# A change to a kernel

A Trainium2 kernel in Tile for eight cores. Each change is traced through the code before it is run; then its result is given, and at the end why.

## The inputs

From the reference program:

~~~python
D_MODEL = 1024
BATCH = 1
SEQ = 512
DEPTH = 2
GRID_W = 64
CTX_LEN = 256
HEAD_DIM = 64
NORM_EPS = 1e-6
NA_HEADS = 8
NA_WIN_ROWS = 8
NA_WIN_COLS = 16
NA_W = NA_HEADS * HEAD_DIM
SW_HEADS = 8
SW_KV_HEADS = 2
SW_WINDOW = 128
SW_BLOCK = 128
SW_QW = SW_HEADS * HEAD_DIM
SW_KVW = SW_KV_HEADS * HEAD_DIM
ROPE_THETA = 10000.0
ROPE_FREQS = HEAD_DIM // 4
CONV_WIDTH = 512
CONV_K = 3
D_FF = -(-8 * D_MODEL // (3 * 256)) * 256
N_BRANCHES = 3
IN_SPLITS = (NA_W, NA_W, NA_W, SW_QW, SW_KVW, SW_KVW, CONV_WIDTH, CONV_WIDTH, CONV_WIDTH, N_BRANCHES * D_MODEL)
N_IN = sum(IN_SPLITS)
kernel_name = "hybrid_dit_natten_swa_shortconv"
_drawn_inputs = setup_float32
def setup_float32(seed: int = 0) -> dict:
    key = jax.random.key(0)
    ks = jax.random.split(key, 20)
    f32 = jnp.float32
    def nrm(k, shape, scale):
        return jax.random.normal(k, shape, f32) * scale
    return {
        "x": nrm(ks[0], (BATCH, SEQ, D_MODEL), 1.0),
        "c": nrm(ks[1], (BATCH, D_MODEL), 1.0),
        "ctx": nrm(ks[2], (BATCH, CTX_LEN, D_MODEL), 1.0),
        "c_ctx": nrm(ks[3], (D_MODEL,), 1.0),
        "w_ada": nrm(ks[4], (DEPTH, D_MODEL, 6 * D_MODEL), 0.5 * D_MODEL ** -0.5),
        "b_ada": nrm(ks[5], (DEPTH, 6 * D_MODEL), 0.02),
        "norm1_g": 1.0 + nrm(ks[6], (DEPTH, D_MODEL), 0.02),
        "norm2_g": 1.0 + nrm(ks[7], (DEPTH, D_MODEL), 0.02),
        "w_in": nrm(ks[8], (DEPTH, D_MODEL, N_IN), D_MODEL ** -0.5),
        "b_gate": nrm(ks[9], (DEPTH, N_BRANCHES * D_MODEL), 0.02),
        "na_rpb": nrm(ks[10], (DEPTH, NA_HEADS, 2 * NA_WIN_ROWS - 1, 2 * NA_WIN_COLS - 1), 0.1),
        "sw_sink": nrm(ks[11], (DEPTH, SW_HEADS), 1.0),
        "conv_w": nrm(ks[12], (DEPTH, CONV_K, CONV_WIDTH), CONV_K ** -0.5),
        "w_br_a": nrm(ks[13], (DEPTH, NA_W, D_MODEL), NA_W ** -0.5),
        "w_br_b": nrm(ks[14], (DEPTH, SW_QW, D_MODEL), SW_QW ** -0.5),
        "w_br_c": nrm(ks[15], (DEPTH, CONV_WIDTH, D_MODEL), CONV_WIDTH ** -0.5),
        "w_o": nrm(ks[16], (DEPTH, D_MODEL, D_MODEL), D_MODEL ** -0.5),
        "w_ffn_up": nrm(ks[17], (DEPTH, D_MODEL, 2 * D_FF), D_MODEL ** -0.5),
        "w_ffn_down": nrm(ks[18], (DEPTH, D_FF, D_MODEL), D_FF ** -0.5),
        "final_norm_g": 1.0 + nrm(ks[19], (D_MODEL,), 0.02),
    }
def setup_float32(seed=0):
    import zlib
    import numpy as np
    out = dict(_drawn_inputs(seed))
    spreads = {}
    factors = {'norm1_g': 5.477,
     'norm2_g': 26.578,
     'b_gate': 8.0,
     'na_rpb': 64.0,
     'sw_sink': 8.0,
     'final_norm_g': 7.929}
    for name, (base, spread) in spreads.items():
        noise = np.random.default_rng([zlib.crc32(name.encode()), seed]).standard_normal(out[name].shape)
        drawn = base * np.exp(spread * noise) if base else spread * noise
        out[name] = __import__('jax').numpy.asarray(drawn.astype(out[name].dtype))
    for name, factor in factors.items():
        out[name] = (out[name] * factor).astype(out[name].dtype)
    return out
def setup_inputs():
    return {k: jnp.asarray(v).astype(jnp.bfloat16) for k, v in setup_float32(0).items()}
~~~

## The kernel

This version passes the check below. Parts that the changes do not touch are left out, as marked.

~~~python
from concourse import mybir
import concourse.bass as bass
import numpy as np
import ml_dtypes
ALU = mybir.AluOpType
ACTF = mybir.ActivationFunctionType
AXL = mybir.AxisListType
BF = mybir.dt.bfloat16
F32 = mybir.dt.float32
AX = ("core_a", "core_b", "hbm")
NEG = -1.0e30
def input_shard_spec():
    return {
        "na_rpb": (None, AX, None, None),
        "sw_sink": (None, AX),
        "conv_w": (None, None, AX),
    }
def _constants():
    ident = np.eye(128, dtype=np.float32)
    perm = np.zeros((128, 128), np.float32)
    for d in range(32):
        perm[64 + 32 + d, 64 + d] = -1.0
# ... lines 23 to 57 left out
def kernel(tc, ins, outs):
# ... lines 59 to 63 left out
    scr = nc.dram_tensor("rpb_pad", [2, 512], BF)
    toe = nc.dram_tensor("rpb_toe", [6, 16, 15, 32], BF)
    toe2 = nc.dram_tensor("rpb_rows", [6, 16, 8, 256], BF)
    from contextlib import ExitStack
    with ExitStack() as es:
# ... lines 69 to 75 left out
        def ps1(dt=F32):
            return pp.tile([128, 512] if dt == F32 else [128, 1024], dt, name="pb1", tag="pb1")
        def ps2():
            return pp2.tile([128, 1024], F32, name="pb2", tag="pb2")
        SYNC = mybir.DependencyInfo(mybir.DependencyClass.Sync, mybir.DependencyReason.DATA)
        def hold(dma, on):
            if on is not None:
                tc.add_manual_dep(dma.ins, on.ins.name, SYNC, reason="keep the DMA queues free for an exchange")
        flow = []
        def bulk(dma, on=None):
            hold(dma, on)
            if len(flow) >= 3:
                hold(dma, flow[-3])
            flow.append(dma)
        pid = nc.sync.partition_id()
        sy, ac = nc.sync, nc.scalar
        ksm = cp.tile([128, 384], BF, name="ksm")
        prc = cp.tile([16, 128], BF, name="prc")
        prm1 = cp.tile([128, 128], BF, name="prm1")
        prm2 = cp.tile([20, 128], BF, name="prm2")
        xall = wp.tile([128, 6, 1024], BF, name="xall", tag="wab")
        xin = [xall[:, i, :] for i in range(6)]
        epst = cp.tile([128, 1], F32, name="epst")
# ... lines 99 to 104 left out
        W = [dict(), dict()]
        def load_ada(l, part, on=None):
            wa = ins["w_ada"][l].rearrange("(k p) n -> p k n", p=128)
            if part == 0:
                t = wp.tile([128, 8, 256], BF, name="wadaA", tag="wadaA")
                bulk(sy.dma_start(out=t[:], in_=wa[:, :, 0:2048][:, :, bass.ds(pid * 256, 256)]), on)
            else:
                t = wp.tile([128, 8, 512], BF, name="wadaB", tag="wadaB")
                bulk(sy.dma_start(out=t[:], in_=wa[:, :, 2048:6144][:, :, bass.ds(pid * 512, 512)]), on)
            W[l]["ada%d" % part] = t
        def load_qkv(l, on=None):
            w = ins["w_in"][l].rearrange("(k p) n -> p k n", p=128)
            t = wp.tile([128, 8, 9, 64], BF, name="wqkv", tag="wqkv")
            def seg(i, lo, hi, off):
                (bulk if l else hold)(sy.dma_start(out=t[:, :, i, :], in_=w[:, :, lo:hi][:, :, bass.ds(off, 64)]), on)
            seg(0, 0, 512, pid * 64)
            seg(1, 1536, 2048, pid * 64)
# ... lines 122 to 129 left out
        def load_gate(l, on=None):
            w = ins["w_in"][l].rearrange("(k p) n -> p k n", p=128)
            t = wp.tile([128, 8, 3, 128], BF, name="wgate", tag="wgate")
            for j in range(3):
                bulk(sy.dma_start(out=t[:, :, j, :], in_=w[:, :, 3840 + 1024 * j:4864 + 1024 * j][:, :, bass.ds(pid * 128, 128)]), on)
            W[l]["gate"] = t
        def load_br(l, on=None):
            u = wp.tile([128, 8, 512], BF, name="wc", tag="wc")
            wc = ins["w_br_c"][l].rearrange("(r p) n -> p r n", p=64)
            bulk(sy.dma_start(out=u[0:64], in_=wc[:, :, 0:512]), on)
            bulk(sy.dma_start(out=u[64:128], in_=wc[:, :, 512:1024]), on)
            t = wp.tile([128, 8, 1024], BF, name="wab", tag="wab")
            wa = ins["w_br_a"][l].rearrange("(r p) n -> p r n", p=64)
            wb = ins["w_br_b"][l].rearrange("(r p) n -> p r n", p=64)
            for i in range(2):
                bulk(sy.dma_start(out=t[0:64, 4 * i:4 * i + 4], in_=wa[:, 4 * i:4 * i + 4]), on)
                bulk(sy.dma_start(out=t[64:128, 4 * i:4 * i + 4], in_=wb[:, 4 * i:4 * i + 4]), on)
            W[l]["ab"], W[l]["c"] = t, u
        def load_wo(l, on=None):
            t = wp.tile([128, 8, 1024], BF, name="wo", tag="wo")
            wv = ins["w_o"][l].rearrange("(k p) n -> p k n", p=128)
            for i in range(4):
                bulk(sy.dma_start(out=t[:, 2 * i:2 * i + 2], in_=wv[:, 2 * i:2 * i + 2]), on)
            W[l]["o"] = t
        def load_up(l, on=None):
            t = wp.tile([128, 8, 2, 352], BF, name="wup", tag="wup")
            wv = ins["w_ffn_up"][l].rearrange("(k p) n -> p k n", p=128)
            for i in range(2):
                bulk(sy.dma_start(out=t[:, :, i, :], in_=wv[:, :, 2816 * i:2816 * (i + 1)][:, :, bass.ds(pid * 352, 352)]), on)
            W[l]["up"] = t
        def load_down(l, on=None):
            t = wp.tile([128, 3, 1024], BF, name="wdn", tag="wdn")
            for j in range(3):
                n = 128 if j < 2 else 96
                bulk(sy.dma_start(out=t[0:n, j, :], in_=ins["w_ffn_down"][l][bass.ds(pid * 352 + 128 * j, n), :]), on)
            W[l]["down"] = t
        load_ada(0, 0)
        for i in range(4):
# ... lines 168 to 174 left out
        ones = cp.tile([128, 128], BF, name="ones")
        nc.vector.memset(ones[:], 1.0)
        prT = cp.tile([128, 164], F32, name="prT")
        PF, PBG, PCV, PC = 128, 136, 142, 148
# ... lines 179 to 181 left out
        dummy = cp.tile([1, 1], F32, name="dummy")
        def table(f):
            nc.scalar.activation(dummy[:], epst[0:1, 0:1], f)
        table(ACTF.Exp)
        cth = cp.tile([128, 16], F32, name="cth")
        nc.scalar.activation(cth[:], prT[:, PC:PC + 16], ACTF.Tanh, scale=0.5)
        csf = cp.tile([128, 16], F32, name="csf")
        nc.vector.scalar_tensor_tensor(out=csf[:], in0=cth[:], scalar=1.0, in1=prT[:, PC:PC + 16], op0=ALU.add, op1=ALU.mult)
        csb = cp.tile([128, 8, 2], BF, name="csb")
        nc.vector.tensor_scalar(out=csb[:].rearrange("p k v -> p v k"), in0=csf[:].rearrange("p (v k) -> p v k", v=2),
                                scalar1=0.5, scalar2=None, op0=ALU.mult)
        KNA = cp.tile([128, 768], BF, name="KNA")
        KSW = cp.tile([128, 768], BF, name="KSW")
        U = cp.tile([128, 772], BF, name="U")
        QSW = cp.tile([128, 768], BF, name="QSW")
# ... lines 197 to 202 left out
        def stream(nm, v, T):
            s = Stream()
            s.nm, s.v, s.T, s.N, s.c0, s.u0 = nm, v, T, 8 * T, (0, 512)[v], (1, 515)[v]
            s.H = cp.tile([128, 8, 8, T], BF, name="H" + nm)
            s.G = cp.tile([128, 8, 3, T], BF, name="G" + nm)
            s.C = cp.tile([128, 8, T], BF, name="C" + nm)
            s.AB = cp.tile([128, 8, T], BF, name="AB" + nm)
            s.np, s.mp = (4, 2) if v == 0 else (2, 4)
            s.DR = [cp.tile([128, 8, s.mp, T], BF, name="DR%s%d" % (nm, j)) for j in range(s.np)]
            s.xT = cp.tile([128, 8, T], F32, name="xT" + nm)
            s.H0 = s.H[:].rearrange("p r k t -> p (r k t)").rearrange("p (k n) -> p k n", k=8)
            return s
        X, C = stream("x", 0, 64), stream("c", 1, 32)
        X.pieces, C.pieces = ((0, 2), (2, 3), (5, 3)), ((0, 8),)
        def half(i):
            s = Stream()
            s.nm, s.v, s.T, s.N, s.np, s.mp, s.pieces = "cx"[i], 0, 32, 256, 2, 4, X.pieces
            sl = slice(32 * i, 32 * i + 32)
            s.H, s.xT = X.H[:, :, :, sl], X.xT[:, :, sl]
            s.DR = [X.DR[2 * i + j][:].rearrange("p r m t -> p (r m t)").rearrange("p (r m t) -> p r m t", r=8, m=4) for j in range(2)]
            return s
        HALF = [half(0), half(1)]
        mat = [cp.tile([128, 8, 4], F32, name="ma%d" % l) for l in range(2)]
        mbt = [cp.tile([128, 8, 8], F32, name="mb%d" % l) for l in range(2)]
        oall = X.H[:].rearrange("p r k t -> p (r k t)").rearrange("p (r n) -> p r n", r=8)
        shared = [t[:] for s in (X, C) for t in [s.H, s.G, s.C, s.AB] + s.DR] + [t[:] for t in mat + mbt]
        cc = es.enter_context(tc.collective(replica_groups=G8, shared_outs=shared, sems=48))
        semi = [0]
        def xchg(dst, src, **kw):
            sm = cc.sems[semi[0]]
            semi[0] += 1
            inc = cc.remote_dma_broadcast_einops(dst, src, remote_sem=sm, **kw)
            cc.wait_inc(sm, inc, acquire=[dst])
        MOD = [dict(), dict()]
        K = {}
        def bc(ap, n, t):
            return ap.to_broadcast([128, n, t])
        def ada_mm(l, part):
            nb = 2 if part == 0 else 4
            w = W[l]["ada%d" % part]
            ps = ps1()
            for mm in range(nb):
                for k in range(8):
                    nc.tensor.matmul(ps[:, 2 * mm:2 * mm + 2], lhsT=w[:, k, 128 * mm:128 * mm + 128], rhs=csb[:, k, :],
                                     start=(k == 0), stop=(k == 7))
            t = sp.tile([128, 2 * nb], F32, name="mods_s%d%d" % (l, part), bufs=1)
            nc.vector.tensor_copy(out=t[:], in_=ps[:, 0:2 * nb])
            xchg((mat if part == 0 else mbt)[l][:], t[:], repeat="R p f -> S p R f")
        def ada_fin(l, part):
            d = (mat if part == 0 else mbt)[l][:]
            n = 16 if part == 0 else 32
            md = cp.tile([128, n, 2], F32, name="mod%d_%d" % (l, part))
            c0 = 48 * l + 16 * part
            nc.vector.tensor_tensor(out=md[:], in0=d.rearrange("p r (m v) -> p (r m) v", v=2),
                                    in1=prT[:, c0:c0 + n].unsqueeze(2).to_broadcast([128, n, 2]), op=ALU.add)
            m = MOD[l]
            def scale(sc, goff, name):
                t = cp.tile([128, 8, 2], F32, name=name)
                nc.vector.scalar_tensor_tensor(out=t[:], in0=sc, scalar=1.0,
                                               in1=prT[:, goff:goff + 8].unsqueeze(2).to_broadcast([128, 8, 2]),
                                               op0=ALU.add, op1=ALU.mult)
                return t
            if part == 0:
                m["sh1"] = md[:, 0:8, :]
                m["s1"] = scale(md[:, 8:16, :], 96 + 8 * l, "s1_%d" % l)
            else:
                nc.vector.tensor_scalar(out=md[:, 0:8, :], in0=md[:, 0:8, :], scalar1=0.5, scalar2=None, op0=ALU.mult)
                m["g1"], m["sh2"], m["g2"] = md[:, 0:8, :], md[:, 8:16, :], md[:, 24:32, :]
                m["s2"] = scale(md[:, 16:24, :], 112 + 8 * l, "s2_%d" % l)
        ss0 = cp.tile([128, 6], F32, name="ss0")
        sd0 = cp.tile([128, 6], F32, name="sd0")
        rs0 = cp.tile([128, 6], F32, name="rs0")
        dg0 = cp.tile([128, 6, 128], BF, name="dg0")
        wps = ps1()
        def heat0(n):
            for _ in range(n):
                nc.tensor.matmul(wps[:, 0:384], lhsT=ident, rhs=ksm[:], start=True, stop=True)
        def sq(i):
            if i in (1, 3):
                j1 = tp.tile([128, 1024], BF, name="junk", tag="t1", bufs=1)
                nc.vector.scalar_tensor_tensor(out=j1[:], in0=xin[i], scalar=1.0, in1=xin[i], op0=ALU.mult, op1=ALU.mult,
                                               accum_out=ss0[:, i:i + 1])
            else:
                j2 = tp.tile([128, 1024], BF, name="junk2", tag="t2", bufs=1)
                nc.scalar.activation(j2[:], xin[i], ACTF.Square, accum_out=ss0[:, i:i + 1])
        def rs_diag(a, b):
            nc.scalar.activation(sd0[:, a:b], ss0[:, a:b], ACTF.Sqrt, scale=1.0 / 1024, bias=epst[:])
            nc.vector.reciprocal(rs0[:, a:b], sd0[:, a:b])
            for q in range(a, b):
                nc.vector.tensor_scalar(out=dg0[:, q, :], in0=ident, scalar1=rs0[:, q:q + 1], scalar2=None, op0=ALU.mult)
# ... lines 293 to 304 left out
        nc.vector.tensor_copy(out=prT[:, 0:128], in_=t_ps[:, 0:128])
        ada_fin(0, 0)
        def late_loads():
            scr_ap, toe_ap = scr[:, :], toe[:, :, :, :]
            offs = (0, -8, -16)
            xown = tp.tile([96, 1024], BF, name="xown", tag="xown", bufs=1)
            kbg = cp.tile([128, 768 + 256 + 1024], BF, name="kbg")
            zt = cp.tile([2, 512], BF, name="zt")
            sinkb = cp.tile([128, 2], BF, name="sinkb")
# ... lines 314 to 323 left out
            t = wp.tile([128, 8, 3, 128], BF, name="wgate", tag="wgate")
            W[0]["gate"] = t
            w = ins["w_in"][0].rearrange("(k p) n -> p k n", p=128)
            def gl(j):
                sy.dma_start(out=t[:, :, j, :], in_=w[:, :, 3840 + 1024 * j:4864 + 1024 * j][:, :, bass.ds(pid * 128, 128)])
# ... lines 329 to 331 left out
            def toe1(l):
                for i in range(3):
                    sy.dma_start(out=toe[3 * l + i].rearrange("i a j -> a i j"),
                                 in_=bass.AP(tensor=scr_ap.tensor, offset=l * 512 + 16 + 15 + offs[i], ap=[[31, 15], [-1, 16], [1, 32]]))
            def toe_2(l):
                for i in range(3):
                    idx = 3 * l + i
                    sy.dma_start(out=toe2[idx], in_=bass.AP(tensor=toe_ap.tensor, offset=idx * 7680 + 7 * 32, ap=[[480, 16], [-32, 8], [1, 256]]))
            def raw_(l):
                rr = []
                for i in range(3):
                    raw = tp.tile([128, 8, 32], BF, name="rpbraw%d%d" % (l, i), tag="rpbraw%d%d" % (l, i), bufs=1)
                    sy.dma_start(out=raw[:].rearrange("p k j -> p (k j)"), in_=toe2[3 * l + i].rearrange("c r j -> (c r) j"))
                    rr.append(raw)
                K["rr%d" % l] = rr
            toe1(0)
# ... lines 348 to 363 left out
        def nab_make(l):
            row = []
            for i in range(3):
                bt = cp.tile([128, 256], BF, name="nab%d" % i, tag="nab%d" % i)
                nc.gpsimd.tensor_tensor(
                    out=bt[:].rearrange("p (g c k) -> p g k c", g=4, k=8),
                    in0=K["rr%d" % l][i][:].rearrange("p k (g c) -> p g k c", g=4),
                    in1=K["mna"][i].rearrange("p (g c k) -> p g k c", g=4, k=8), op=ALU.add)
                row.append(bt)
            K["nab%d" % l] = row
        hbg = cp.tile([128, 6], F32, name="hbg")
        convd = cp.tile([128, 6, 128], BF, name="convd")
        def warm(n, rhs):
            p = ps1()
            w = rhs.shape[-1]
            for _ in range(n):
                nc.tensor.matmul(p[:, 0:w], lhsT=ident, rhs=rhs, start=True, stop=True)
        def add_gated(s, acc, a, n, gate):
            if isinstance(acc, list):
# ... lines 383 to 386 left out
            if n != 4 or s.T != 64:
                sl = slice(a, a + n)
                t = tp.tile([128, 8, s.T], F32, name="rt", tag="rt" + s.nm, bufs=1)
                nc.vector.tensor_tensor(out=t[:, sl], in0=acc[:, 0:n * s.T].rearrange("p (m t) -> p m t", m=n),
# ... lines 391 to 396 left out
        def resid(s, st, acc, a, n, gate, sc, vsq=False):
            T, sl = s.T, slice(a, a + n)
            if a == 0:
                st["xs"] = tp.tile([128, 8, T], BF, name="xsq", tag="xsq" + s.nm, bufs=1)
                st["xn"] = tp.tile([128, 8, T], F32, name="xn", tag="xn" + s.nm, bufs=1)
            add_gated(s, acc, a, n, gate)
            if vsq:
                nc.vector.tensor_tensor(out=st["xs"][:, sl], in0=s.xT[:, sl], in1=s.xT[:, sl], op=ALU.mult)
            else:
                nc.scalar.activation(st["xs"][:, sl], s.xT[:, sl], ACTF.Square)
            if a + n == 8:
# ... lines 408 to 410 left out
        def stat_mm(s, st, a, n):
            if a == 0:
                st["ss"] = ps1()
            for k in range(a, a + n):
                nc.tensor.matmul(st["ss"][:, 0:s.T], lhsT=ones[:], rhs=st["xs"][:, k, :], start=(k == 0), stop=(k == 7))
        def rstd(s, st, exp=True):
            T = s.T
            sd = sp.tile([128, T], F32, name="sd", tag="sd" + s.nm, bufs=1)
            nc.scalar.activation(sd[:], st["ss"][:, 0:T], ACTF.Sqrt, scale=1.0 / 1024, bias=epst[:])
            if exp:
                table(ACTF.Exp)
            rs = sp.tile([128, T], F32, name="rs", tag="rs" + s.nm, bufs=1)
            nc.vector.reciprocal(rs[:], sd[:])
            return rs
        def norm_mod(s, st, sh, keep=0, exp=True):
            T = s.T
            rs = rstd(s, st, exp)
            h = tp.tile([128, 8, T], BF, name="hs", tag="hs" + s.nm, bufs=1)
            for a, n in s.pieces:
                sl = slice(a, a + n)
                nc.vector.tensor_tensor(out=st["xn"][:, sl], in0=st["xn"][:, sl], in1=rs[:].unsqueeze(1).to_broadcast([128, n, T]), op=ALU.mult)
                nc.vector.tensor_tensor(out=h[:, sl], in0=st["xn"][:, sl], in1=bc(sh[:, sl, s.v:s.v + 1], n, T), op=ALU.add)
                xchg(s.H[:, :, sl, :], h[:, sl, :], repeat="R p k t -> S p R k t")
                if keep:
                    warm(keep, h[:, sl, :].rearrange("p k t -> p (k t)"))
        def attend(units, fillers, spread):
            live = [dict() for _ in units]
            def stage0(i):
                live[i]["S"] = ps2()
                units[i]["qk"](live[i]["S"])
            def stage1(i):
                u, d = units[i], live[i]
                n = u["n"]
                negm = sp.tile([128, 1], F32, name="negm", tag="negm")
                nc.vector.reduce_max(negm[:], d["S"][:, 0:n], axis=AXL.X, negate=True)
                d["P"] = tp.tile([128, 641], BF, name="P", tag="P")
                d["rsum"] = sp.tile([128, 1], F32, name="rsum", tag="rsum")
                nc.scalar.activation(d["P"][:, 0:n], d["S"][:, 0:n], ACTF.Exp, bias=negm[:], accum_out=d["rsum"][:])
            def stage1c(i):
                u, d = units[i], live[i]
                nk = len(u["v"])
                rinv = sp.tile([128, 1], F32, name="rinv", tag="rinv")
                nc.vector.reciprocal(rinv[:], d["rsum"][:])
                nc.vector.tensor_scalar(out=d["P"][:, 0:128 * nk], in0=d["P"][:, 0:128 * nk], scalar1=rinv[:], scalar2=None, op0=ALU.mult)
            def stage2(i):
                u, d = units[i], live[i]
                nk = len(u["v"])
                d["pt"] = ps1(BF)
                for j in range(nk):
                    nc.tensor.transpose(d["pt"][:, 128 * j:128 * j + 128], d["P"][:, 128 * j:128 * j + 128], ident)
            def stage2c(i):
                u, d = units[i], live[i]
                nk = len(u["v"])
                pt = d["pt"]
                d["PT"] = tp.tile([128, 640], BF, name="PT", tag="PT")
                if u["sw"]:
                    nc.scalar.copy(d["PT"][:, 0:nk * 128], pt[:, 0:nk * 128])
                else:
                    nc.vector.tensor_copy(out=d["PT"][:, 0:nk * 128], in_=pt[:, 0:nk * 128])
            def stage3(i):
                u, d = units[i], live[i]
                d["o"] = o = ps1()
                nk = len(u["v"])
                for j, vc in enumerate(u["v"]):
                    nc.tensor.matmul(o[:, 0:128], lhsT=vc, rhs=d["PT"][:, 128 * j:128 * j + 128], start=(j == 0), stop=(j == nk - 1))
# ... lines 476 to 498 left out
        def layer(l):
            L = Layer()
            L.m, L.l = MOD[l], l
            L.buf = {}
            return L
        def rhs(L, s, k, H=None):
            if L.l == 0 and H is None:
                return s.H0[:, k, :]
            return s.H[:, :, k, :]
        def proj(L, s, w_ap):
            p = ps1()
            for k in range(8):
                L.last = nc.tensor.matmul(p[:, 0:s.N], lhsT=w_ap(k), rhs=rhs(L, s, k), start=(k == 0), stop=(k == 7))
            return p
        def to_gm(dst):
            return dst.rearrange("p (g c r) -> p r g c", g=8, r=8)
        def from_nat(src):
            return src.rearrange("p (r g c) -> p r g c", g=8, r=8)
        def tiles_qkv(L):
            L.QNA = tp.tile([128, 768], BF, name="QNA", tag="QNA", bufs=1)
            L.VTN = tp.tile([128, 768], BF, name="VTN", tag="VTN", bufs=1)
            L.VTS = tp.tile([128, 512], BF, name="VTS", tag="VTS", bufs=1)
            L.V = tp.tile([128, 13, 128], BF, name="V", tag="V", bufs=1)
            L.rawq = tp.tile([128, 512], BF, name="raw", tag="raw")
            L.rawk = tp.tile([128, 512], BF, name="raw", tag="raw")
        def ev_q(L, p):
            nc.scalar.mul(L.rawq[:], p, 0.125)
            nc.scalar.mul(to_gm(L.QNA[:, 0:512]), from_nat(p), 0.125)
        def ev_k(L, p):
            nc.vector.tensor_copy(out=L.rawk[:], in_=p)
            nc.vector.tensor_copy(out=to_gm(KNA[0:64, 0:512]), in_=from_nat(p[0:64]))
        def ev_v(L, p):
            nc.scalar.copy(to_gm(L.VTN[:, 0:512]), from_nat(p))
            nc.scalar.copy(L.VTS[:], p)
        def ev_kc(L, p):
            nc.scalar.copy(KNA[0:64, 512:768], p[0:64, 0:256])
            nc.scalar.copy(KSW[64:128, 512:768], p[64:128, 0:256])
        def ev_vc(L, p):
            nc.scalar.copy(L.VTN[:, 512:768], p[:, 0:256])
        def rope(raw, dst):
            pr = ps1()
            nc.tensor.matmul(pr[:], lhsT=perm, rhs=raw[:], start=True, stop=True)
            t1 = tp.tile([128, 512], F32, name="t1", tag="t1", bufs=1)
            nc.gpsimd.tensor_tensor(out=t1[64:128], in0=raw[64:128], in1=K["c"][64:128], op=ALU.mult)
            t2 = tp.tile([128, 512], F32, name="t2", tag="t2", bufs=1)
            nc.vector.tensor_tensor(out=t2[64:128], in0=pr[64:128], in1=K["s"][64:128], op=ALU.mult)
            nc.vector.tensor_tensor(out=dst[64:128, 0:512], in0=t1[64:128], in1=t2[64:128], op=ALU.add)
        def v_tokens(L, part):
            V, VTN, VTS = L.V, L.VTN, L.VTS
            lo, hi = ((0, 7), (7, 11), (11, 13))[part]
            srcs = [VTN[:, 64 * s:64 * s + 128] for s in range(7)] + [VTS[:, 128 * n:128 * n + 128] for n in range(4)] + \
                   [VTN[:, 512 + 128 * j:640 + 128 * j] for j in range(2)]
            vp = ps1(BF)
            for i in range(lo, hi):
                nc.tensor.transpose(vp[:, 128 * (i - lo):128 * (i - lo) + 128], srcs[i], ident)
            ov = V[:, lo:hi, :].rearrange("p a b -> p (a b)")
            (nc.vector.tensor_copy if part == 1 else nc.scalar.copy)(ov, vp[:, 0:128 * (hi - lo)])
        def q_ctx(L, p):
            nc.scalar.mul(L.QNA[:, 512:768], p[:, 0:256], 0.125)
            nc.scalar.mul(QSW[:, 512:768], p[:, 0:256], 0.125)
        def conv1(L, s):
            N = s.N
            p3 = proj(L, s, lambda k: W[L.l]["qkv"][:, k, 384:512])
            cxs = tp.tile([128, N], BF, name="cxs", tag="cxs" + s.nm, bufs=1)
            cgs = tp.tile([128, N], BF, name="cgs", tag="cgs" + s.nm, bufs=1)
            nc.scalar.copy(cxs[64:128, :], p3[0:64, 0:N])
            nc.scalar.copy(cgs[64:128, :], p3[64:128, 0:N])
            L.buf["conv" + s.nm] = (cxs, cgs)
        def conv2(L, s):
            conv2_out(L, s, proj(L, s, lambda k: W[L.l]["qkv"][:, k, 448:576]))
        def conv2_out(L, s, p4):
            N, u0 = s.N, s.u0
            cxs, cgs = L.buf["conv" + s.nm]
            nc.scalar.copy(cgs[0:64, :], p4[0:64, 0:N])
            nc.vector.tensor_tensor(out=U[64:128, u0:u0 + N], in0=p4[64:128, 0:N], in1=cxs[64:128, :], op=ALU.mult)
        def halves(L, s, w_ap, done):
            b = []
            def part(k0):
                if k0 == 0:
                    b.append(ps1())
                for k in range(k0, k0 + 4):
                    nc.tensor.matmul(b[0][:, 0:s.N], lhsT=w_ap(k), rhs=rhs(L, s, k), start=(k == 0), stop=(k == 7))
                if k0:
                    done(b[0])
            return [lambda: part(0), lambda: part(4)]
        def conv2_parts(L, s):
            return halves(L, s, lambda k: W[L.l]["qkv"][:, k, 448:576], lambda p: conv2_out(L, s, p))
        def gate_parts(L, s, j):
            return halves(L, s, lambda k: W[L.l]["gate"][:, k, j, :], lambda p: gate_out(L, s, j, p))
        def conv3(L, s):
            N, u0 = s.N, s.u0
            cgs = L.buf["conv" + s.nm][1]
            y = ps1()
            for j in range(3):
                nc.tensor.matmul(y[:, 0:N], lhsT=convd[:, 3 * L.l + j, :], rhs=U[:, u0 - 1 + j:u0 - 1 + j + N],
                                 start=(j == 0), stop=(j == 2))
            cs = tp.tile([128, 8, s.T], BF, name="cs", tag="cs" + s.nm, bufs=1)
            nc.vector.tensor_tensor(out=cs[:].rearrange("p s t -> p (s t)"), in0=y[:, 0:N], in1=cgs[:], op=ALU.mult)
            xchg(s.C[:], cs[:], rearrange="R p S t -> S p R t")
        def gate(L, s, j):
            gate_out(L, s, j, proj(L, s, lambda k: W[L.l]["gate"][:, k, j, :]))
        def gate_out(L, s, j, p):
            if j == 0:
                L.buf["g" + s.nm] = tp.tile([128, 8, 3, s.T], BF, name="gs", tag="gs" + s.nm, bufs=1)
            g = L.buf["g" + s.nm]
            nc.scalar.activation(g[:, :, j, :], p[:, 0:s.N].rearrange("p (s t) -> p s t", s=8), ACTF.Tanh,
                                 scale=0.5, bias=hbg[:, 3 * L.l + j:3 * L.l + j + 1])
            if j == 2:
                xchg(s.G[:], g[:], rearrange="R p S j t -> S p R j t")
        def units_x(L):
            l, V = L.l, L.V
            ab = L.buf["abx"] = tp.tile([128, 8, 64], BF, name="ab_s", tag="absx", bufs=1)
            nab = K["nab%d" % l]
            units = []
            starts = [0, 1, 3, 4]
            for b in range(4):
                def qk(S, b=b):
                    s0 = starts[b]
                    q = L.QNA[:, 128 * b:128 * b + 128]
                    nc.tensor.matmul(S[:, 0:256], lhsT=q, rhs=KNA[:, 64 * s0:64 * s0 + 256], start=True, stop=False)
                    nc.tensor.matmul(S[:, 0:256], lhsT=ident, rhs=nab[(0, 1, 1, 2)[b]][:], start=False, stop=True)
                    nc.tensor.matmul(S[:, 256:512], lhsT=q, rhs=KNA[:, 512:768], start=True, stop=True)
                def out(o, b=b):
                    nc.vector.tensor_copy(
                        out=ab[0:64, :, 16 * b:16 * b + 16].rearrange("p r (g c) -> p g r c", g=2),
                        in_=o[0:64, 0:128].rearrange("p (g c r) -> p g r c", g=2, r=8))
                s0 = starts[b]
                na_u = dict(qk=qk, n=512, v=[V[:, s0, :], V[:, s0 + 2, :], V[:, 11, :], V[:, 12, :]], out=out, sw=False)
                n = b
                blocks = [x for x in (n - 1, n, n + 1) if 0 <= x < 4]
                kk = 256 + 128 * len(blocks)
                def qk2(S, n=n, blocks=blocks, kk=kk):
                    q = QSW[:, 128 * n:128 * n + 128]
                    nc.tensor.matmul(S[:, 0:256], lhsT=q, rhs=KSW[:, 512:768], start=True, stop=True)
                    for i, kb in enumerate(blocks):
                        r = S[:, 256 + 128 * i:384 + 128 * i]
                        nc.tensor.matmul(r, lhsT=q, rhs=KSW[:, 128 * kb:128 * kb + 128], start=True, stop=(kb == n))
                        if kb != n:
                            nc.tensor.matmul(r, lhsT=ident, rhs=K["mprev"] if kb < n else K["mnext"], start=False, stop=True)
                    nc.tensor.matmul(S[:, kk:kk + 1], lhsT=ident, rhs=K["sink"][:, l:l + 1], start=True, stop=True)
                def out2(o, n=n):
                    nc.scalar.copy(ab[64:128, 2 * n:2 * n + 2, :].rearrange("p s t -> p (s t)"), o[64:128, 0:128])
                sw_u = dict(qk=qk2, n=kk + 1, v=[V[:, 11, :], V[:, 12, :]] + [V[:, 7 + kb, :] for kb in blocks], out=out2, sw=True)
                units += [sw_u, na_u]
            return units
        def units_c(L):
            V = L.V
            ab = L.buf["abc"] = tp.tile([128, 8, 32], BF, name="ab_c", tag="absc", bufs=1)
            units = []
            for n in range(2):
                def qk(S, n=n):
                    nc.tensor.matmul(S[:, 0:256], lhsT=L.QNA[:, 512 + 128 * n:640 + 128 * n], rhs=KNA[:, 512:768], start=True, stop=True)
                def out(o, n=n):
                    nc.vector.tensor_copy(out=ab[0:64, 4 * n:4 * n + 4, :].rearrange("p s t -> p (s t)"), in_=o[0:64, 0:128])
                def qk2(S, n=n):
                    nc.tensor.matmul(S[:, 0:256], lhsT=QSW[:, 512 + 128 * n:640 + 128 * n], rhs=KSW[:, 512:768], start=True, stop=True)
                    nc.tensor.matmul(S[:, 256:257], lhsT=ident, rhs=K["sink"][:, 0:1], start=True, stop=True)
                def out2(o, n=n):
                    nc.scalar.copy(ab[64:128, 4 * n:4 * n + 4, :].rearrange("p s t -> p (s t)"), o[64:128, 0:128])
# ... lines 658 to 660 left out
        def send_ab(L, s):
            xchg(s.AB[:], L.buf["ab" + s.nm][:], rearrange="R p S t -> S p R t")
        def merge_c(L, s):
            T = s.T
            Wc = W[L.l]["c"]
            C0, C1 = ps1(), ps1()
            for mi in range(4):
                for R in range(8):
                    nc.tensor.matmul(C0[:, mi * T:mi * T + T], lhsT=Wc[0:64, R, 128 * mi:128 * mi + 128], rhs=s.C[0:64, R, :],
                                     start=(R == 0), stop=(R == 7))
                    nc.tensor.matmul(C1[:, mi * T:mi * T + T], lhsT=Wc[64:128, R, 128 * mi:128 * mi + 128], rhs=s.C[64:128, R, :],
                                     start=(R == 0), stop=(R == 7))
            L.buf["t" + s.nm] = tp.tile([128, 8, T], F32, name="mtc", tag="mtc" + s.nm, bufs=1)
            L.buf["C" + s.nm] = (C0, C1)
            for g in range(2):
                gate_c(L, s, g)
        def gate_c(L, s, g):
            T = s.T
            t, (C0, C1) = L.buf["t" + s.nm], L.buf["C" + s.nm]
            nc.vector.scalar_tensor_tensor(out=t[:, 4 * g:4 * g + 4], in0=s.G[:, 4 * g:4 * g + 4, 2, :], scalar=1.0,
                                           in1=(C0, C1)[g][:, 0:4 * T].rearrange("p (m t) -> p m t", m=4), op0=ALU.add, op1=ALU.mult)
        def merge_ab(L, s, a, n):
            T = s.T
            Wab = W[L.l]["ab"]
            if a == 0:
                L.buf["mg" + s.nm] = tp.tile([128, 8, T], BF, name="mg", tag="mg" + s.nm, bufs=1)
            mg, tcs = L.buf["mg" + s.nm], L.buf["t" + s.nm]
            AB = ps2()
            A, B = AB[:, 0:512], AB[:, 512:1024]
            for mi in range(n):
                cm = (a + mi) * 128
                for R in range(8):
# ... lines 693 to 695 left out
                    nc.tensor.matmul(B[:, mi * T:mi * T + T], lhsT=Wab[64:128, R, cm:cm + 128], rhs=s.AB[64:128, R, :],
                                     start=(R == 0), stop=(R == 7))
            sl = slice(a, a + n)
            t = []
            for j, src in ((0, A), (1, B)):
                t.append(tp.tile([128, n, T], F32, name="mt%d" % j, tag="mt%d" % j + s.nm, bufs=1))
# ... lines 702 to 705 left out
        def wo_x(L, half, out):
            mg, Wo, T = L.buf["mgx"], W[L.l]["o"], 64
            def mm(p, m, lo, hi):
                for k in range(lo, hi):
                    nc.tensor.matmul(p, lhsT=Wo[:, k, 128 * m:128 * m + 128], rhs=mg[:, k, :], start=(k == 0), stop=(k == 7))
            if half == 0:
# ... lines 712 to 714 left out
                for m in range(6):
                    mm(out[m], m, 0, 4)
            else:
                for m in range(6):
                    mm(out[m], m, 4, 8)
                t = ps2()
                for m in (6, 7):
                    out.append(t[:, (m - 6) * T:(m - 6) * T + T])
                    mm(out[m], m, 0, 8)
        def wo_c(L, s):
            mg, Wo, T = L.buf["mg" + s.nm], W[L.l]["o"], 32
            acc = ps1()
            for mi in range(8):
                for k in range(8):
                    nc.tensor.matmul(acc[:, mi * T:mi * T + T], lhsT=Wo[:, k, 128 * mi:128 * mi + 128], rhs=mg[:, k, :],
                                     start=(k == 0), stop=(k == 7))
            return acc
        def up(L, s, *js):
            Wu, N = W[L.l]["up"], s.N
            acc = []
            for j in js:
                acc += [(ps1(), j, 0), (ps1(), j, 1)]
            for a, n in s.pieces if len(js) > 1 else ((0, 8),):
                for ps, j, i in acc:
                    mw = 128 if j < 2 else 96
                    for k in range(a, a + n):
                        L.up_mm = nc.tensor.matmul(ps[0:mw, 0:N], lhsT=Wu[:, k, i, 128 * j:128 * j + mw], rhs=s.H[:, :, k, :],
                                                   start=(k == 0), stop=(k == 7))
            for x, j in enumerate(js):
                up_out(L, s, j, acc[2 * x][0], acc[2 * x + 1][0])
        def up_out(L, s, j, pg, pu):
            if j == 0:
                L.buf["at" + s.nm] = tp.tile([128, 3, s.N], BF, name="actt", tag="actt" + s.nm, bufs=1)
            at, N = L.buf["at" + s.nm], s.N
            mw = 128 if j < 2 else 96
            th = tp.tile([128, 512], F32, name="th", tag="t%d" % (1 + j % 2), bufs=1)
            nc.scalar.activation(th[0:mw, 0:N], pg[0:mw, 0:N], ACTF.Tanh, scale=0.5)
            nc.vector.scalar_tensor_tensor(out=th[0:mw, 0:N], in0=th[0:mw, 0:N], scalar=1.0, in1=pg[0:mw, 0:N],
                                           op0=ALU.add, op1=ALU.mult)
            nc.vector.scalar_tensor_tensor(out=at[0:mw, j, :], in0=th[0:mw, 0:N], scalar=0.5,
                                           in1=pu[0:mw, 0:N], op0=ALU.mult, op1=ALU.mult)
        def up_parts(L, s, j):
            acc = []
            def mm(i):
                acc.append(ps1())
                mw = 128 if j < 2 else 96
                for k in range(8):
                    L.up_mm = nc.tensor.matmul(acc[-1][0:mw, 0:s.N], lhsT=W[L.l]["up"][:, k, i, 128 * j:128 * j + mw], rhs=s.H[:, :, k, :],
                                               start=(k == 0), stop=(k == 7))
            return [lambda: mm(0), lambda: mm(1), lambda: up_out(L, s, j, acc[0], acc[1])]
        def down(L, s, mm, act=False):
            T, N, mp = s.T, s.N, s.mp
            at, wd = L.buf["at" + s.nm], W[L.l]["down"]
            if mm % mp == 0:
                L.buf["ds" + s.nm] = tp.tile([128, 8, mp, T], BF, name="dss", tag="dss" + s.nm)
            ds_ = L.buf["ds" + s.nm]
            acc = ps1()
            for j in range(3):
                mw = 128 if j < 2 else 96
                nc.tensor.matmul(acc[:, 0:N], lhsT=wd[0:mw, j, 128 * mm:128 * mm + 128], rhs=at[0:mw, j, :],
                                 start=(j == 0), stop=(j == 2))
            o, i = ds_[:, :, mm % mp, :], acc[:, 0:N].rearrange("p (s t) -> p s t", s=8)
            if mm % 2 or act:
                nc.scalar.copy(o, i)
            else:
                nc.vector.tensor_copy(out=o, in_=i)
            if mm % mp == mp - 1:
                xchg(s.DR[mm // mp][:], ds_[:], rearrange="R p S m t -> S p R m t")
        def sums(L, s, pc, sacc):
            T, mp = s.T, s.mp
            per = 4 if s.v == 0 else 8
            if (pc * mp) % per == 0:
                sacc.append(ps2())
            o = (pc * mp % per) * T
            for R in range(8):
                nc.tensor.matmul(sacc[-1][:, o:o + mp * T], lhsT=ident, rhs=s.DR[pc][:, R], start=(R == 0), stop=(R == 7))
        L = layer(0)
# ... lines 792 to 795 left out
        def q_k(k):
            nc.tensor.matmul(pq[:, 0:512], lhsT=wq[:, k, 0:128], rhs=X.H0[:, k, :], start=(k == 0), stop=(k == 7))
        def c_k(k):
            tcx = ps1()
            for i in range(2):
                nc.tensor.matmul(tcx[:, 128 * i:128 * i + 128], lhsT=xin[4 + i][:, 128 * k:128 * k + 128], rhs=dg0[:, 4 + i, :], start=True, stop=True)
            nc.scalar.activation(C.H0[:, k, :], tcx[:, 0:256], ACTF.Identity, scale=m0["s1"][:, k, 1:2], bias=m0["sh1"][:, k, 1:2])
        for k in range(8):
            tx = ps1()
            for i in range(4):
                nc.tensor.matmul(tx[:, 128 * i:128 * i + 128], lhsT=xin[i][:, 128 * k:128 * k + 128], rhs=dg0[:, i, :], start=True, stop=True)
            if k in (3, 6):
                nc.scalar.activation(X.H0[:, k, :], tx[:, 0:512], ACTF.Identity, scale=m0["s1"][:, k, 0:1], bias=m0["sh1"][:, k, 0:1])
            else:
                nc.vector.tensor_scalar(out=X.H0[:, k, :], in0=tx[:, 0:512], scalar1=m0["s1"][:, k, 0:1],
                                        scalar2=m0["sh1"][:, k, 0:1], op0=ALU.mult, op1=ALU.add)
# ... lines 812 to 822 left out
        ev_q(L, pq[:, 0:512])
        ev_k(L, proj(L, X, lambda k: wq[:, k, 128:256]))
        p = proj(L, X, lambda k: wq[:, k, 256:384])
        rope(L.rawq, QSW)
        ev_v(L, p)
        p = proj(L, C, lambda k: wq[:, k, 128:256])
        rope(L.rawk, KSW)
        ev_kc(L, p)
# ... lines 831 to 833 left out
        nc.vector.tensor_scalar(out=hbg[:], in0=prT[:, PBG:PBG + 6], scalar1=0.5, scalar2=None, op0=ALU.mult)
        ev_vc(L, proj(L, C, lambda k: wq[:, k, 256:384]))
        q_ctx_p = proj(L, C, lambda k: wq[:, k, 0:128])
        table(ACTF.Exp)
        nab_make(0)
        q_ctx(L, q_ctx_p)
        v_tokens(L, 2)
        v_tokens(L, 0)
        v_tokens(L, 1)
        conv1(L, X)
        for i in range(3):
            nc.gpsimd.tensor_scalar(out=convd[:, i, :], in0=sel, scalar1=prT[:, PCV + i:PCV + i + 1], scalar2=None, op0=ALU.mult)
        u = units_x(L)
        u = [u[0], u[2], u[1], u[4], u[3], u[6], u[5], u[7]]
        attend(u, conv2_parts(L, X) + [lambda: conv3(L, X)] + gate_parts(L, X, 0) + gate_parts(L, X, 1) +
               [lambda: ada_mm(0, 1)] + gate_parts(L, X, 2), 8)
        send_ab(L, X)
        for i in range(3, 6):
            nc.gpsimd.tensor_scalar(out=convd[:, i, :], in0=sel, scalar1=prT[:, PCV + i:PCV + i + 1], scalar2=None, op0=ALU.mult)
        t_ps = ps1(BF)
        for k in range(8):
            nc.tensor.transpose(t_ps[:, 96 * k:96 * k + 96], K["xown"][:, 128 * k:128 * k + 128], ident[0:96, 0:96])
        tv = t_ps[:, 0:768].rearrange("p (k t) -> p k t", k=8)
        nc.scalar.copy(X.xT[:], tv[:, :, 0:64])
        nc.scalar.copy(C.xT[:], tv[:, :, 64:96])
        merge_c(L, X)
        conv1(L, C)
        ada_fin(0, 1)
        m = MOD[0]
        merge_ab(L, X, 0, 4)
# ... lines 864 to 872 left out
        for g in range(2):
            resid(X, st, accs, 4 * g, 4, m["g1"], m["s2"][:, :, 0:1])
        conv3(L, C)
        stat_mm(X, st, 0, 4)
        stat_mm(X, st, 4, 4)
        norm_mod(X, st, m["sh2"])
        u0, u1, u2 = [up_parts(L, X, j) for j in range(3)]
        def u0_end():
            u0[1]()
            u0[2]()
        def gates_c():
            for j in range(3):
                gate(L, C, j)
            warm(3, K["c"])
        def u0_start():
            u0[0]()
            load_ada(1, 1, L.up_mm)
            load_qkv(1)
            load_gate(1)
        attend(units_c(L), [gates_c, lambda: ada_mm(1, 0), u0_start, u0_end, u1[0]], 6)
        send_ab(L, C)
        for f in u1[1:] + u2:
# ... lines 895 to 897 left out
        merge_ab(L, C, 0, 8)
        down(L, X, 0, act=True)
        down(L, X, 1)
        acc = wo_c(L, C)
        st = {}
        resid(C, st, acc, 0, 8, m["g1"], m["s2"][:, :, 1:2])
        for mm in range(2, 4):
            down(L, X, mm, act=True)
        stat_mm(C, st, 0, 8)
        norm_mod(C, st, m["sh2"])
        sx = []
        for mm in range(4, 8):
            down(L, X, mm)
        sums(L, X, 0, sx)
        ada_mm(1, 1)
        sums(L, X, 1, sx)
        ada_fin(1, 0)
        m1 = MOD[1]
        v0, v1, v2 = [up_parts(L, C, j) for j in range(3)]
# ... lines 917 to 922 left out
        st = {}
        resid(X, st, sx[0], 0, 4, m["g2"], m1["s1"][:, :, 0:1])
        v1[0]()
        stat_mm(X, st, 0, 4)
        resid(X, st, sx[1], 4, 4, m["g2"], m1["s1"][:, :, 0:1])
        stat_mm(X, st, 4, 4)
        norm_mod(X, st, m1["sh1"])
        for f in v1[1:] + v2:
            f()
        ada_fin(1, 1)
        for mm in range(8):
            down(L, C, mm)
        L0 = L
        L = layer(1)
        tiles_qkv(L)
        wq = W[1]["qkv"]
        nab_make(1)
        pq, pk = ps1(), ps1()
        for a, n in X.pieces:
# ... lines 942 to 951 left out
        resid(C, st, sc_[0], 0, 8, MOD[0]["g2"], m1["s1"][:, :, 1:2])
        p = proj(L, X, lambda k: wq[:, k, 256:384])
        stat_mm(C, st, 0, 8)
        norm_mod(C, st, m1["sh1"])
        ev_v(L, p)
        conv1(L, X)
        rope(L.rawq, QSW)
        rope(L.rawk, KSW)
        v_tokens(L, 0)
        v_tokens(L, 1)
        ev_kc(L, proj(L, C, lambda k: wq[:, k, 128:256]))
        load_br(1, L.last)
        load_wo(1)
        ev_vc(L, proj(L, C, lambda k: wq[:, k, 256:384]))
        v_tokens(L, 2)
        m = m1
        u = units_x(L)
        u = [u[0], u[2], u[1], u[4], u[3], u[6], u[5], u[7]]
        attend(u, conv2_parts(L, X) + [lambda: conv3(L, X)] + gate_parts(L, X, 0) + gate_parts(L, X, 1) + gate_parts(L, X, 2), 8)
        send_ab(L, X)
        warm(2, K["c"])
        merge_c(L, X)
        merge_ab(L, X, 0, 4)
        load_up(1, L.ab_mm)
        load_down(1)
        merge_ab(L, X, 4, 4)
        table(ACTF.Sqrt)
        st, accs = {}, []
        wo_x(L, 0, accs)
        wo_x(L, 1, accs)
        for g in range(2):
            resid(X, st, accs, 4 * g, 4, m["g1"], m["s2"][:, :, 0:1])
            stat_mm(X, st, 4 * g, 4)
        warm(10, K["c"])
        norm_mod(X, st, m["sh2"], exp=False)
        warm(8, K["c"])
        A, B = HALF
        for s in HALF:
            up(L, s, 0, 1)
            up(L, s, 2)
        table(ACTF.Sqrt)
        fg = prT[:, PF:PF + 8].unsqueeze(2)
        ov = outs[0][0].rearrange("(r h p) n -> h p r n", p=32, h=2)
        def resid2(s, acc):
            st = {}
            for g in range(2):
                sums(L, s, g, acc)
                resid(s, st, acc[g], 4 * g, 4, m["g2"], fg, vsq=True)
            return st
        def end2(i, s, st, mid=lambda: None):
            stat_mm(s, st, 0, 8)
            rs = rstd(s, st, False)
            yb = tp.tile([128, 8, 32], BF, name="yb", tag="hs" + s.nm, bufs=1)
            nc.vector.tensor_tensor(out=yb[:], in0=st["xn"][:], in1=rs[:].unsqueeze(1).to_broadcast([128, 8, 32]), op=ALU.mult)
            mid()
            os_ = tp.tile([128, 512], BF, name="os", tag="os%d" % i, bufs=1)
            for g in range(2):
                op = ps1(BF)
                for k in range(4):
                    nc.tensor.transpose(op[0:32, 128 * k:128 * k + 128], yb[:, 4 * g + k, :], ident)
                po = slice(64 * i + 32 * g, 64 * i + 32 * g + 32)
                if g and i:
                    nc.vector.tensor_copy(out=os_[po, :], in_=op[0:32, 0:512])
                else:
                    nc.scalar.copy(os_[po, :], op[0:32, 0:512])
                xchg(oall[po], os_[po, :], repeat="R p f -> S p R f")
                nc.sync.dma_start(out=ov[i][:, :, 512 * g:512 * g + 512], in_=oall[po])
        sA, sB = [], []
        for mm in range(8):
            down(L, A, mm)
        for mm in range(8):
            down(L, B, mm, act=True)
        stA, stB = resid2(A, sA), []
        end2(0, A, stA, lambda: stB.append(resid2(B, sB)))
        end2(1, B, stB[0])
~~~

## The check

Each version is built for the chip and then run in the instruction-level simulator with its race detector on. The run must end, and the outputs must be finite and agree with the reference within bounds. A version can fail by a data race, a semaphore race, a deadlock, NaN or inf, wrong values, a read of memory that it has not written, or a refusal by the build. The simulator fills memory that was never written with NaN and refuses most reads of bytes that still belong to an earlier tile. Tile gives a tile its slot at its first write; tiles of one tag take their slots in the order in which the code first writes them, while other ready work may be reordered; a deadlock over slots is found when the kernel is built.

## Change 1, to the kernel above

~~~diff
--- before.py
+++ after.py
@@ -224,6 +224,7 @@
         HALF = [half(0), half(1)]
         mat = [cp.tile([128, 8, 4], F32, name="ma%d" % l) for l in range(2)]
         mbt = [cp.tile([128, 8, 8], F32, name="mb%d" % l) for l in range(2)]
+        oallA = C.H[:].rearrange("p r k t -> p (r k t)").rearrange("p (r n) -> p r n", r=8)
         oall = X.H[:].rearrange("p r k t -> p (r k t)").rearrange("p (r n) -> p r n", r=8)
         shared = [t[:] for s in (X, C) for t in [s.H, s.G, s.C, s.AB] + s.DR] + [t[:] for t in mat + mbt]
         cc = es.enter_context(tc.collective(replica_groups=G8, shared_outs=shared, sems=48))
@@ -845,7 +846,8 @@
             nc.gpsimd.tensor_scalar(out=convd[:, i, :], in0=sel, scalar1=prT[:, PCV + i:PCV + i + 1], scalar2=None, op0=ALU.mult)
         u = units_x(L)
         u = [u[0], u[2], u[1], u[4], u[3], u[6], u[5], u[7]]
-        attend(u, conv2_parts(L, X) + [lambda: conv3(L, X)] + gate_parts(L, X, 0) + gate_parts(L, X, 1) +
+        g1 = gate_parts(L, X, 1)
+        attend(u, gate_parts(L, X, 0) + conv2_parts(L, X) + g1[:1] + [lambda: conv3(L, X)] + g1[1:] +
                [lambda: ada_mm(0, 1)] + gate_parts(L, X, 2), 8)
         send_ab(L, X)
         for i in range(3, 6):
@@ -929,7 +931,6 @@
         norm_mod(X, st, m1["sh1"])
         for f in v1[1:] + v2:
             f()
-        ada_fin(1, 1)
         for mm in range(8):
             down(L, C, mm)
         L0 = L
@@ -964,10 +965,12 @@
         load_wo(1)
         ev_vc(L, proj(L, C, lambda k: wq[:, k, 256:384]))
         v_tokens(L, 2)
+        ada_fin(1, 1)
         m = m1
         u = units_x(L)
         u = [u[0], u[2], u[1], u[4], u[3], u[6], u[5], u[7]]
-        attend(u, conv2_parts(L, X) + [lambda: conv3(L, X)] + gate_parts(L, X, 0) + gate_parts(L, X, 1) + gate_parts(L, X, 2), 8)
+        g1 = gate_parts(L, X, 1)
+        attend(u, gate_parts(L, X, 0) + conv2_parts(L, X) + g1[:1] + [lambda: conv3(L, X)] + g1[1:] + gate_parts(L, X, 2), 8)
         send_ab(L, X)
         warm(2, K["c"])
         merge_c(L, X)
@@ -986,9 +989,12 @@
         norm_mod(X, st, m["sh2"], exp=False)
         warm(8, K["c"])
         A, B = HALF
-        for s in HALF:
-            up(L, s, 0, 1)
-            up(L, s, 2)
+        up(L, A, 0, 1)
+        up(L, A, 2)
+        up(L, B, 0, 1)
+        for mm in range(8):
+            down(L, A, mm)
+        up(L, B, 2)
         table(ACTF.Sqrt)
         fg = prT[:, PF:PF + 8].unsqueeze(2)
         ov = outs[0][0].rearrange("(r h p) n -> h p r n", p=32, h=2)
@@ -1009,18 +1015,26 @@
                 op = ps1(BF)
                 for k in range(4):
                     nc.tensor.transpose(op[0:32, 128 * k:128 * k + 128], yb[:, 4 * g + k, :], ident)
-                po = slice(64 * i + 32 * g, 64 * i + 32 * g + 32)
-                if g and i:
-                    nc.vector.tensor_copy(out=os_[po, :], in_=op[0:32, 0:512])
+                if i == 0:
+                    po = slice(64 * g, 64 * g + 64)
+                    for q in range(2):
+                        nc.vector.tensor_copy(out=os_[64 * g + 32 * q:64 * g + 32 * q + 32, 0:256], in_=op[0:32, 256 * q:256 * q + 256])
+                    xchg(oallA[po], os_[po, 0:256], repeat="R p f -> S p R f")
+                    for q in range(2):
+                        c0 = 512 * g + 256 * q
+                        nc.sync.dma_start(out=ov[i][:, :, c0:c0 + 256], in_=oallA[64 * g + 32 * q:64 * g + 32 * q + 32])
                 else:
-                    nc.scalar.copy(os_[po, :], op[0:32, 0:512])
-                xchg(oall[po], os_[po, :], repeat="R p f -> S p R f")
-                nc.sync.dma_start(out=ov[i][:, :, 512 * g:512 * g + 512], in_=oall[po])
-        sA, sB = [], []
-        for mm in range(8):
-            down(L, A, mm)
-        for mm in range(8):
-            down(L, B, mm, act=True)
-        stA, stB = resid2(A, sA), []
-        end2(0, A, stA, lambda: stB.append(resid2(B, sB)))
-        end2(1, B, stB[0])
+                    po = slice(32 * g, 32 * g + 32)
+                    if g:
+                        nc.vector.tensor_copy(out=os_[po, :], in_=op[0:32, 0:512])
+                    else:
+                        nc.scalar.copy(os_[po, :], op[0:32, 0:512])
+                    xchg(oall[po], os_[po, :], repeat="R p f -> S p R f")
+                    nc.sync.dma_start(out=ov[i][:, :, 512 * g:512 * g + 512], in_=oall[po])
+        def down_b(*mms):
+            for mm in mms:
+                down(L, B, mm, act=True)
+        stA = resid2(A, [])
+        down_b(0, 1, 2, 3)
+        end2(0, A, stA, lambda: down_b(4, 5, 6, 7))
+        end2(1, B, resid2(B, []))
~~~

### Trace

1. The diff, hunk by hunk:
 - A view `oallA` of `C.H`, [128, 8, 256], is added beside `oall` over `X.H`.
 - Layer 0 attention fillers are reordered: gate 0 first, then conv2, the first half of gate 1, conv3, the second half of gate 1. Tags `pb1`, `gsx`, `csx`.
 - `ada_fin(1, 1)` leaves its place before the layer 0 `down(L, C, mm)`.
 - It returns after `v_tokens(L, 2)` of layer 1, and the layer 1 fillers are reordered in the same way.
 - `up` for A, then `up(L, B, 0, 1)`, all of `down(L, A, mm)`, then `up(L, B, 2)`. Tags `pb1`, `acttc`, `acttx`, `dssc`, `t1`, `t2`.
 - The tail: half 0 goes out through `oallA` in 64-partition, 256-column sends; half 1 uses `oall[0:64]`; `down` of B surrounds the statistics of A.

2. Shapes of `oallA`. `C.H` is [128, 8, 8, 32], so 2048 elements a partition, and "p (r n)" with r=8 gives n=256. `C.H[:]` is in `shared`, as the first entry of C's list, so the remote destination is a registered buffer. No tile is added.

3. Do the filler lists keep their lengths and closures? Layer 0 had 2+1+2+2+1+2 = 10, and now has 2+2+1+1+1+1+2 = 10. Layer 1 has 9 both times. `gate_parts(L, X, 1)` is called once and sliced, so `g1[0]` and `g1[1]` share one list `b`; `part(4)` finds `b[0]`. Gate j=0 still makes `L.buf["gx"]` before j=1 and j=2 use it. `conv2_out` runs before `conv3`, so the `U` rows and `cgs` halves are written first. `convd` columns come from gpsimd before `attend` in layer 0 and, for 3 to 5, long before layer 1.

4. Can the open accumulator of `g1[0]` starve `pb1`? Between its two halves now stand `conv3`'s `y` and whatever the attention stages take (attend is partly left out). `y` is freed by one Vector multiply whose inputs are `y` and `cgs`, `pt` by a copy, `o` by a copy; none of these needs `g1[1]`. The open bank is one slot, as an open half already was between fillers, and slots come from a free pool. In the accumulation itself, `g1[0]` runs k=0..3 with start on k=0, and `y` is another tile, hence another bank; the Trainium skill's PSUM page confines a first matmul's clearing to its own bank, so the partial sum survives.

5. Gate weights in layer 0 are needed slightly sooner: `gl(j)` writes `W[0]["gate"]` under that name, and the read of it takes a tracked wait. The calls of `gl` are in lines left out. In layer 1 `load_gate(1)` waits for the `wgate` slot, last read by `gates_c`, which precedes `u0_start` in the filler list. Nothing there waits on layer 1.

6. Who reads what `ada_fin(1, 1)` makes? It fills `g1`, `sh2`, `g2`, `s2` of `MOD[1]`. Between old and new places the printed reads are `MOD[0]["g2"]`, `m1["s1"]` and, in `norm_mod`, `m1["sh1"]`; the last two come from `ada_fin(1, 0)`. Lines 942 to 951 are left out. The first printed use of the moved names is `resid(X, st, accs, 4 * g, 4, m["g1"], m["s2"]...)`, after `m = m1`. Its source `mbt[1]` was exchanged by `ada_mm(1, 1)` in layer 0 and has no second writer. `MOD[1]` is the same dict as `L.m`, so nothing is lost by lateness.

7. The up and down order. A has nm "c" and B has nm "x", so `L.buf["atc"]` and `L.buf["atx"]` differ. `down(L, A, 0)` reads `at[0:mw, j, :]` for j=0..2, written by `up(L, A, 0, 1)` and `up(L, A, 2)`. For B, j=0 creates the tile, j=1 writes it, eight downs of A follow, then j=2 writes row 2, with `at` fetched from the dict. `down_b` begins after that. At most four `pb1` tiles are taken together by `up(…, 0, 1)`, as formerly.

8. Exchange counts. A sends DR at mm=3 and mm=7, B the same, and `end2` sends twice for each half: eight in this stretch before and after. Each takes a fresh `cc.sems[semi[0]]`, so the total against 48 is unchanged, and every core runs the same Python order. No semaphore is shared by two exchanges.

9. Half 0 data, g=0: `op` has 512 columns from k=0..3. q=0 copies columns 0:256 to `os_[0:32, 0:256]`, q=1 columns 256:512 to `os_[32:64, 0:256]`. The send covers partitions 0 to 63 and lands as [64, 8, 256]. The store for q=1 takes `oallA[32:64]` to columns 256:512. g=1, q=1: `os_[96:128]`, `oallA[96:128]`, c0 = 768, columns 768:1024. All 1024 columns are covered once. The copies are Vector reads of bf16 PSUM from partition 0 into SBUF at 0, 32, 64, 96, with one tensor input; legal, the byte offset 512 being element-aligned.

10. Half 1 data: `po` is 0:32 and 32:64 in `os_` (tag `os1`) and `oall`; each send fills [32, 8, 512], each store puts 512 columns at 512g. Complete.

11. May a fast core overwrite a slow core's `C.H` that is still being read? The last printed reads are the layer 1 projections `ev_kc(...)` and `ev_vc(...)`. The half 0 send follows `resid2(A, [])`, which sums `s.DR` from every rank. A slow core's DR send follows copies of its down matmuls, and the skill's tensor engine page has matmuls start and complete in program order on that engine; besides, `send_ab` needs V and keys evacuated from those projections. Every receiver has therefore finished reading. The earlier exchange writes to `C.H` were awaited before those projections.

12. The same question for `oall` over `X.H[0:64]`: the readers include `up(L, B, 2)`, which now runs after DR of A may already be sent. Had half 0 still used `X.H`, that would be open. Half 1 is sent only after `resid2(B, [])`, needing DR of B from all ranks; each such value contracts j=0..2 of `at`, so it depends on B's last up. A's ups precede on the same engine. Both partition ranges 0:32 and 32:64 are covered by this chain.

13. DR buffers: A uses `X.DR[0]`, `X.DR[1]` and B `X.DR[2]`, `X.DR[3]`, so the early sends of A cannot touch B's. Their former readers are the layer 0 `sums(L, X, …)`, many exchanges back. `resid2` with `[]` appends one `ps2` for each g, since mp=4 and per=4, and `acc[g]` exists when read.

14. Inside `end2(0, …)`, `mid` runs four downs of B between the `yb` multiply and the transposes. `ss` is evacuated by `rstd` before `mid`; `dssx` is not `hsc`. `end2(1, …)` evaluates `resid2(B, [])` first, after all downs of B are written. No cycle appears.

15. Weighing: counts, shapes and names agree. The riskiest new access is the remote write into `C.H`, closed by the need for every rank's DR of A in `sums(L, s, g, acc)`; next is `X.H` against the later `up(L, B, 2)`, closed by DR of B. The left-out parts of attend and the loads leave a small doubt. The forecast is a pass.

Verdict before the run: it passes the check (chance of passing: 87 in 100).

### Result

The version passed the check.

## Why change 1 passed

A near version failed with a data race:

~~~text
concourse.bass_interp.WorkerRaceCondition: Worker process crashed during simulation: 1 (exit code 1), 3 (exit code 1), 4 (exit code 1), 5 (exit code 1), 7 (exit code 1)
Worker 1 raised bass_rust.RaceCondition: Multi-core race on Hx_170: prior op issued by core 0, current op issued by core 3 (detected on core 0)
WRITE(Hx_170) without proper synchronization with prior op READ(Hx_170) which is core 0 PE instruction #3612, but this WRITE is only synchronized with core 0 PE instructions through #3594.
[cut]
~~~

From that version to this one:

~~~diff
--- before.py
+++ after.py
@@ -225,4 +225,5 @@
         mat = [cp.tile([128, 8, 4], F32, name="ma%d" % l) for l in range(2)]
         mbt = [cp.tile([128, 8, 8], F32, name="mb%d" % l) for l in range(2)]
+        oallA = C.H[:].rearrange("p r k t -> p (r k t)").rearrange("p (r n) -> p r n", r=8)
         oall = X.H[:].rearrange("p r k t -> p (r k t)").rearrange("p (r n) -> p r n", r=8)
         shared = [t[:] for s in (X, C) for t in [s.H, s.G, s.C, s.AB] + s.DR] + [t[:] for t in mat + mbt]
@@ -1015,11 +1016,20 @@
                 for k in range(4):
                     nc.tensor.transpose(op[0:32, 128 * k:128 * k + 128], yb[:, 4 * g + k, :], ident)
-                po = slice(64 * i + 32 * g, 64 * i + 32 * g + 32)
-                if g or i == 0:
-                    nc.vector.tensor_copy(out=os_[po, :], in_=op[0:32, 0:512])
+                if i == 0:
+                    po = slice(64 * g, 64 * g + 64)
+                    for q in range(2):
+                        nc.vector.tensor_copy(out=os_[64 * g + 32 * q:64 * g + 32 * q + 32, 0:256], in_=op[0:32, 256 * q:256 * q + 256])
+                    xchg(oallA[po], os_[po, 0:256], repeat="R p f -> S p R f")
+                    for q in range(2):
+                        c0 = 512 * g + 256 * q
+                        nc.sync.dma_start(out=ov[i][:, :, c0:c0 + 256], in_=oallA[64 * g + 32 * q:64 * g + 32 * q + 32])
                 else:
-                    nc.scalar.copy(os_[po, :], op[0:32, 0:512])
-                xchg(oall[po], os_[po, :], repeat="R p f -> S p R f")
-                nc.sync.dma_start(out=ov[i][:, :, 512 * g:512 * g + 512], in_=oall[po])
+                    po = slice(32 * g, 32 * g + 32)
+                    if g:
+                        nc.vector.tensor_copy(out=os_[po, :], in_=op[0:32, 0:512])
+                    else:
+                        nc.scalar.copy(os_[po, :], op[0:32, 0:512])
+                    xchg(oall[po], os_[po, :], repeat="R p f -> S p R f")
+                    nc.sync.dma_start(out=ov[i][:, :, 512 * g:512 * g + 512], in_=oall[po])
         def down_b(*mms):
             for mm in mms:
~~~

The easiest place to break is the final output send of half 0, because remote cores write it into a buffer that matmuls of the slowest core may still be reading. In the near version that buffer was `oall`, a view of `X.H`, and the send for i=0 went out while another core could still be reading `X.H` for half B. The message fits: a write of `Hx_170` by core 3 met a TensorE read on core 0, instruction #3612, while the write was ordered only after core 0's instructions through #3594. In the order of the code, the only matmuls that read `X.H` after A's downs are those of `up(L, B, 2)`. Half 0's send rests on A's DR values from every core, which come from `down(L, A, mm)`, and that stands before `up(L, B, 2)`. `cc.wait_inc` holds no engine and no sender by itself: here a core's own later accesses to the acquired buffer wait for the count, so the reads of DR in `sums` order the send after A's downs and nothing orders it after the later reads of `X.H` on the other cores.

`oallA = C.H[:]...` removes the overlap. The last printed reads of `C.H` are the layer 1 projections behind `ev_kc` and `ev_vc`; every core's A values descend from them through attention. Half 1 still goes to `X.H`, but after `resid2(B, [])`, which needs B's DR values from all cores, and those need `at[0:mw, j, :]` for j=2, hence `up(L, B, 2)`. The rule comes from the code and the message: a remote write needs to be ordered after every receiver's last read, here by a data chain.

On a chip. No chip run of this version is shown, and a pass in the simulator leaves that open.

The trace in hindsight. The forecast was right. Step 12 decided it: "Had half 0 still used `X.H`, that would be open", which is what the near version ran into; step 11 gives the chain for `C.H`. Step 8 counts correctly: A and B send DR twice each, which is four, and `end2` sends four, so the stretch has eight before and after. Step 15 ranks the `C.H` write first, and it is the line that cured the race.

Steps 4 and 5 rested partly on left-out lines (attend, the `gl` calls), and step 6 on lines 942 to 951; the pass settles those doubts for the simulator.

To carry over. When matmuls are moved later than an exchange, check for each remote write into a reused shared buffer that what it waits for is ordered, on every receiving core, after that core's last read of the buffer.
